# A change to a kernel

A Trainium2 kernel in raw Bass. Each change is traced through the code before it is run; then its result is given, and at the end why.

## The inputs

From the reference program:

~~~python
D_MODEL = 1024
BATCH = 1
SEQ = 256
DEPTH = 2
N_META = 16
BLOCK = 128
SSD_HEADS = 8
SSD_HEAD_DIM = 64
SSD_D = SSD_HEADS * SSD_HEAD_DIM
SSD_GROUPS = 2
SSD_STATE = 64
SSD_CONV = 4
SSD_CONV_DIM = SSD_D + 2 * SSD_GROUPS * SSD_STATE
FOX_HEADS = 4
FOX_HEAD_DIM = 64
FOX_D = FOX_HEADS * FOX_HEAD_DIM
MLA_HEADS = 4
MLA_Q_LORA = 256
MLA_KV_LORA = 128
MLA_NOPE = 64
MLA_ROPE = 32
MLA_V = 64
MLA_D = MLA_HEADS * MLA_V
ROPE_THETA = 10000.0
D_MIX = SSD_D + FOX_D + MLA_D
IN_SIZES = [SSD_D, SSD_CONV_DIM, SSD_HEADS,
            FOX_D, FOX_D, FOX_D, FOX_HEADS,
            MLA_Q_LORA, MLA_KV_LORA, MLA_ROPE]
N_IN = sum(IN_SIZES)
IN_SPLITS = [int(s) for s in np.cumsum(IN_SIZES)[:-1]]
D_FF = 2816
ALPHA = (2 * DEPTH) ** 0.25
BETA = (8 * DEPTH) ** -0.25
EPS = 1e-5
POOL_WIDTH = D_MODEL // 4
FOURIER_WIDTH = D_MODEL // 4
ATTN_WIDTH = D_MODEL // 2
POOL_WINDOWS = (2, 4, 8, 16)
N_POOL_GROUPS = len(POOL_WINDOWS)
POOL_GROUP_DIM = POOL_WIDTH // N_POOL_GROUPS
def setup_inputs(seed=0):
    out = dict(first_inputs(seed))
    for name, value in second_inputs(seed + 1).items():
        if name != "x":
            out[name + "_2"] = value
    return out
def setup_inputs(seed=0):
    import zlib
    import numpy as np
    out = dict(_drawn_inputs(seed))
    spreads = {}
    factors = {'conv_b': 3.887,
     'd_skip': 8.0,
     'ssd_norm_g': 5.646,
     'mla_q_norm_g': 8.0,
     'mla_kv_norm_g': 8.0,
     'lam_k1_2': 5.152,
     'lam_k2_2': 8.0}
    for name, (base, spread) in spreads.items():
        noise = np.random.default_rng([zlib.crc32(name.encode()), seed]).standard_normal(out[name].shape)
        drawn = base * np.exp(spread * noise) if base else spread * noise
        out[name] = __import__('jax').numpy.asarray(drawn.astype(out[name].dtype))
    for name, factor in factors.items():
        out[name] = (out[name] * factor).astype(out[name].dtype)
    return out
~~~

## The kernel

This version passes the check below. Parts that the changes do not touch are left out, as marked.

~~~python
from contextlib import ExitStack
import numpy as np
import concourse.bass as bass
from concourse import mybir
F32 = mybir.dt.float32
F32R = mybir.dt.float32r
BF16 = mybir.dt.bfloat16
ALU = mybir.AluOpType
ACT = mybir.ActivationFunctionType
AX_X = mybir.AxisListType.X
P = 128
D = 1024
KD = D // P
DEPTH = 2
SEQ = 256
N_META = 16
# ... lines 17 to 22 stand in the diff
ALPHA = (2 * DEPTH) ** 0.25
EPS1, EPS2 = 1e-5, 1e-6
# ... lines 25 to 27 left out
UP_PAIRS, DOWN_PAIRS = NF, KD
# ... lines 29 to 34 left out
CONV = 4
# ... lines 36 to 44 left out
OUT_T = [T1, T2]
# ... lines 46 to 50 left out
P1 = {}
# ... lines 52 to 55 left out
    P1[_name] = _n
    _n += _w
P1_W = _n
P2 = {}
# ... lines 60 to 62 left out
    P2[_name] = _n
# ... lines 64 to 66 left out
ATT_HEADS = 4
# ... lines 68 to 79 left out
def shape_constants():
# ... lines 81 to 113 left out
    for g, w in enumerate(POOL_WINDOWS):
        for t in range(256):
            lo, hi = max(t - w // 2, 0), min(t + w - w // 2, 256)
# ... lines 117 to 136 left out
        self.sem, self.per_layer, self.start = sem, per_layer, start
    def at(self, layer, n):
        return layer * self.per_layer + (n + self.start)
def build(nc, hidden0, w_up, w_down, w_in1, w_out1, w_in2, w_out2, prm1, prm2, consts, out):
    with ExitStack() as ctx:
        def sb(name, shape, dt=F32):
            return ctx.enter_context(nc.sbuf_tensor(name, shape, dt))
        def sem(name):
            return ctx.enter_context(nc.semaphore(name))
        def signal(name, per_layer, start=0):
            return Signal(sem(name), per_layer, start)
# ... lines 148 to 155 stand in the diff
        silu = sb("silu", [P, 2, T1])
        prod = sb("prod", [P, 2, T1])
        prm = sb("prm", [P, PRM_W])
# ... lines 159 to 170 stand in the diff
        scr = nc.alloc_sbuf_tensor_at("scratch", [P, SCRATCH], F32, offset=hid_at)
        ps = ctx.enter_context(nc.psum_tensor("ps", [P, 8, 512], F32))
# ... lines 173 to 182 left out
            return a
        def con(name, w=128, rows=slice(0, P)):
# ... lines 185 to 190 stand in the diff
        prm_in = sem("prm_in")
        prm_free = sem("prm_free")
# ... lines 193 to 198 left out
        x_ready = sem("x_ready")
# ... lines 200 to 215 left out
        xh_ready = sem("xh_ready")
# ... lines 217 to 263 left out
        cat_hi = signal("cat_hi", KD)
# ... lines 265 to 292 left out
        cat2_hi = signal("cat2_hi", KD)
# ... lines 294 to 334 left out
        FFN_T, UP_T, DOWN_T = FFN_PAIRS // 2, UP_PAIRS // 2, DOWN_PAIRS // 2
        SEC1 = {"ffn1": 0, "in": FFN_T, "out": FFN_T + IN1 // 4, "ffn2": FFN_T + IN1 // 4 + OUTB // 4}
        SEC2 = {"ffn1": 0, "in": FFN_T, "out": FFN_T + IN2 // 4, "ffn2": FFN_T + IN2 // 4 + OUTB // 4}
# ... lines 338 to 342 left out
        D_BANK, S_BANK, O_BANK = (2, 3, 6), (7, 6, 0), (1, 4, 5, 1)
# ... lines 344 to 349 left out
        def _(sp):
            def load_pair(j, src, width):
                sp.dma_start(raw[:, j, 0:2 * width], src).then_inc(raw_landed[j], 16)
# ... lines 353 to 381 left out
            for c in range(2):
                half = slice(c * KD // 2, (c + 1) * KD // 2)
                sp.wait_ge(out_ready, (c + 1) * KD // 2)
                sp.dma_start(out[:, half, :], pj[:, half, 0:T2]).then_inc(stored, 16)
            sp.wait_ge(stored, 32)
        @block.tensor
        def _(pe):
            mm = nc.tensor.matmul
            tr = nc.tensor.transpose
            def three(dst, j, cols, xa, xb, first, last):
                mm(dst, w_lo[:, j, cols], xa, start=first, stop=False)
# ... lines 393 to 410 stand in the diff
            def up(q, turn0, event, T, after_first):
                pe.wait_ge(up_free, q * NF + (CREDIT - 1))
                first_pair(turn0, event, 0, T)
                after_first()
                pe.wait_ge(up_free, q * NF + CREDIT)
                for u in range(2):
                    narrow_unit(turn0, 1, u, ps[:, 2 + u, 0:T], T)
                with pe.Fori(0, (UP_T - 1) // 2) as half:
                    for i in range(4):
                        f, j = half * 4 + (2 + i), i % 2
                        pe.wait_ge(up_free, q * NF + f + (CREDIT - 1))
                        for u in range(2):
                            narrow_unit(turn0 + half * 2 + (1 + i // 2), j, u, ps[:, 2 * j + u, 0:T], T)
            def mean(norm, T):
                pe.wait_ge(h_summed, norm + 1)
                mm(ps[:, 6, 0:T], con("onesD"), h_sum[:, 0:T], start=True, stop=False)
                pe.wait_ge(resid_ready, norm * KD + (KD + CREDIT))
                mm(ps[:, 6, 0:T], con("onesD"), h[:, KD - 1, T1 - T:T1], start=False, stop=True).then_inc(mean_ready, 1)
            def mean_square(sums, last_square, n_squares, T):
# ... lines 430 to 432 left out
                mm(ps[:, 7, 0:T], con("onesD"), pj[:, 2 * KD - 1, 0:T], start=False, stop=True).then_inc(var_ready, 1)
            def variance(l, n):
                mean_square(l * 3 + (n + 1), ln_sq, l * (3 * KD) + (n * KD + KD), T1 if n == 0 else OUT_T[l])
            def variance_chunks(l, T):
                for k in range(KD):
                    pe.wait_ge(ln_sq, l * (3 * KD) + (2 * KD + k + 1))
                    last = mm(ps[:, 7, 0:T], con("onesD"), pj[:, KD + k, 0:T], start=k == 0, stop=k == KD - 1)
                last.then_inc(var_ready, 1)
# ... lines 441 to 446 stand in the diff
                        for u in range(2):
                            if isinstance(it, int) and j == 0:
                                pe.wait_ge(hid_ready, q * NF + (u + 1) * HALF_F)
                            pe.wait_ge(lo_done, turn0 * 4 + it * 4 + (2 * j + u + 1))
                            for c in range(HALF_F):
# ... lines 452 to 458 stand in the diff
                    turn(it)
            def out_proj(turn0, event, resid, T):
                pe.wait_ge(resid_ready, resid * KD + CREDIT)
                first_pair(turn0, event, 4, T)
                for m in range(2, KD):
                    pe.wait_ge(resid_ready, resid * KD + (m - 1 + CREDIT))
                    narrow_unit(turn0 + m // 4, (m // 2) % 2, m % 2, ps[:, 4 + m % 2, 0:T], T)
            def tri_bank(bank, i):
                n, w = TILES[i][1], TRI_W[i]
                return ps[0:n, bank, TRI[i]:TRI[i] + w]
            def mixer1(l, turn0, event):
                def block(i):
                    if i >= 4:
                        pe.wait_ge(proj_scaled.sem, proj_scaled.at(l, i - 3))
                    narrow_unit(turn0 + i // 4, (i // 2) % 2, i % 2, ps[:, i % 4, 0:N1], N1)
                first_pair(turn0, event, 0, N1)
# ... lines 475 to 501 left out
                for i, (t, n) in enumerate(TILES):
                    c = P1["ukv"] + 2 * P
                    dst = ps[0:n, 5, 256 * i:256 * i + 256] if i < 2 else ps[0:n, 4, 0:256]
# ... lines 505 to 534 left out
                for i, (t, n) in enumerate(TILES):
                    for c in range(2):
                        bank, col = (7, 256 * i + P * c) if i < 2 else (6, P * c)
                        last = tr(ps[0:n, bank, col:col + P], pj[:, FV0 + c, t:t + n], ident)
                last.then_inc(vf_t.sem, 1)
                def ssd_d(hh):
# ... lines 541 to 544 left out
                    bank = D_BANK[hh % 3]
# ... lines 546 to 559 left out
                def att_s(n_):
# ... lines 561 to 566 left out
                    bank = S_BANK[n_ % 3]
                    hr = head_rows(n_)
                    for i in (2, 1, 0)[:3 - Q_FIRST[l]]:
                        t, n = QTILES[i]
                        c, kw = S_COL[i], KEYS[i]
                        dst = ps[0:n, bank, c:c + kw]
# ... lines 573 to 584 left out
                def att_t(n_):
# ... lines 586 to 588 left out
                    bank, p = 2 + n_ % 2, prob[:, n_ % 3, :]
# ... lines 590 to 599 left out
                def att_o(n_):
# ... lines 601 to 604 left out
                    if n_ == NH - 2:
                        pe.wait_ge(x_ready, (event + 1) * KD + 5)
# ... lines 607 to 638 left out
                pe.wait_ge(x_ready, (event + 1) * KD + (KD - 1))
            def mixer2(l, turn0, event, norm):
# ... lines 641 to 644 left out
                def att_s(hh):
                    bank = S2_BANK[hh]
                    if hh == 3:
                        pe.wait_ge(exp2_done.sem, exp2_done.at(l, 2))
                    for i in range(2):
                        for j in range(2):
                            dst = ps[:, bank + j, 256 * i:256 * i + T2]
# ... lines 652 to 684 left out
                for b in range(2):
                    dst = ps[:, 6, 256 * b:256 * b + T2]
# ... lines 687 to 729 left out
                def att_o(hh):
                    pe.wait_ge(at2_ready.sem, at2_ready.at(l, hh + 1))
                    dst = ps[:, 6 + hh // 2, 256 * (hh % 2):256 * (hh % 2) + T2]
# ... lines 733 to 752 left out
            for l in range(DEPTH):
                t0, q, e0, r0 = l * TURNS1, l * 2, l * 4, l * 3
                T = OUT_T[l]
                if l == 0:
                    up(q, t0 + SEC1["ffn1"], e0, T1, lambda: None)
                else:
                    up(q, t0 + SEC1["ffn1"], e0, N1, lambda: variance(l - 1, 2))
                pe.wait_ge(consts_in, 16)
                down(q, t0 + SEC1["ffn1"] + UP_T, r0, T1)
                mean(r0, T1)
                pe.wait_ge(prm_in, l * 16 + 16)
                mixer1(l, t0 + SEC1["in"], e0 + 1)
                out_proj(t0 + SEC1["out"], e0 + 2, r0 + 1, T)
                mean(r0 + 1, T)
                up(q + 1, t0 + SEC1["ffn2"], e0 + 3, T + 2, lambda: variance(l, 1))
                down(q + 1, t0 + SEC1["ffn2"] + UP_T, r0 + 2, T)
                mean(r0 + 2, T)
            variance_chunks(DEPTH - 1, T2)
            with pe.Fori(0, DEPTH) as l:
                t0, q, e0, r0 = l * TURNS2 + BLOCK2_TURN, l * 2 + 2 * DEPTH, l * 4 + EVENT2, l * 3 + 3 * DEPTH
                up(q, t0 + SEC2["ffn1"], e0, T2, lambda: rms_mean_square(l * 3))
                down(q, t0 + SEC2["ffn1"] + UP_T, r0, T2)
                pe.wait_ge(prm_in, l * 16 + (16 * DEPTH + 16))
                pe.wait_ge(consts_in, 32)
                mixer2(l, t0 + SEC2["in"], e0 + 1, l * 3 + 1)
                out_proj(t0 + SEC2["out"], e0 + 2, r0 + 1, T2)
                up(q + 1, t0 + SEC2["ffn2"], e0 + 3, T2, lambda: rms_mean_square(l * 3 + 2))
                down(q + 1, t0 + SEC2["ffn2"] + UP_T, r0 + 2, T2)
            rms_mean_square(3 * DEPTH)
        @block.scalar
        def _(act):
            fn = nc.scalar.activation
            def hi_unit(j, u, width):
                c = slice(u * width, (u + 1) * width)
                fn(w_hi[:, j, c], raw[:, j, c], ACT.Copy).then_inc(hi_done, 1)
            def split_hi(turn, j, width, wait_slot=True):
                act.wait_ge(raw_landed[j], turn * 16 + 16)
                if wait_slot:
                    act.wait_ge(unit_used, turn * 4 + (2 * j - 2 + START))
                for u in range(2):
                    hi_unit(j, u, width)
            def second_pair(turn, u):
                act.wait_ge(raw_landed[1], turn * 16 + 16)
                act.wait_ge(unit_used, turn * 4 + (u - 1 + START))
# ... lines 797 to 801 left out
            def up(q, turn0, T, biased):
                def turn(it, next_width):
                    first = isinstance(it, int) and it == 0
                    if first:
                        split_next(turn0, 1, W_NARROW)
                    for j in range(2):
                        if not first:
                            split_next(turn0 + it, j, W_NARROW if j == 0 else next_width)
                        act.wait_ge(gate_ready, q * NF + it * 2 + (j + 1))
                        bias = {"bias": wcol[:, 2 * j:2 * j + 1]} if biased else {}
                        fn(silu[:, j, 0:T], silu[:, j, 0:T], ACT.Silu, **bias).then_inc(silu_done, 1)
                turn(0, W_NARROW)
# ... lines 814 to 821 stand in the diff
                    dst, src = pj[:, KD + m, 0:T], h[:, m, T1 - T:T1]
                else:
                    dst, src = pj[:, bass.ds(m + KD, 1), 0:T], h[:, bass.ds(m, 1), T1 - T:T1]
                fn(dst, src, ACT.Square).then_inc(rms_sq, 1)
            def down(turn0, resid, rms, norm, T, gain=None):
                def turn(it, next_width):
                    for j in range(2):
                        split_next(turn0 + it, j, W_WIDE if j == 0 else next_width)
# ... lines 830 to 843 stand in the diff
            def out_proj(turn0, resid, rms, norm, T, gain=None):
                for p in range(OUTB // 2):
                    if p > 0:
                        split_next(turn0 + p // 2, p % 2, W_NARROW)
                    if p == OUTB // 2 - 1:
                        second_pair(turn0 + OUTB // 4, 0)
                        load_sqrt()
                    if rms:
                        for u in range(2):
# ... lines 853 to 859 stand in the diff
            def layer_norm(norm, gain, bias, next_turn, T):
                fn(x_hi[:, :, T:T + 2], par(P1, bias, 0, KD).rearrange("p (k a) -> p k a", a=1).broadcast_to([P, KD, 2]),
# ... lines 862 to 868 stand in the diff
            def mixer1(l, turn0):
                def pair(p, before=(), between=(), after=()):
# ... lines 871 to 875 left out
                    for i in (2 * p, 2 * p + 1):
                        act.wait_ge(proj_scaled.sem, proj_scaled.at(l, i + 1))
                        fn(pj[:, i, :], pj[:, i, :], ACT.Identity, bias=wblk[:, i:i + 1]).then_inc(proj_ready.sem, 1)
# ... lines 879 to 888 left out
                def latent_squares():
                    act.drain()
                    fn(lat_sq, pj[:, CKV:CKV + 3, :], ACT.Square).then_inc(mla_sq.sem, 1)
# ... lines 892 to 894 left out
                def seeds(c0):
                    act.drain()
                    for c in (c0, c0 + 1):
                        fn(xc[:, c, :], pj[:, XBC0 + c, :], ACT.Identity, bias=par(P1, "convb", c),
                           scale=par(P1, "convw", CONV * c + CONV - 1)).then_inc(conv_seed.sem, 1)
                def queries():
                    act.wait_ge(uq_done.sem, uq_done.at(l, 1))
                    fn(qn, ps[:, 6:8, 0:T1], ACT.Copy)
                    fn(qraw, ps[:, 4, 0:T1], ACT.Copy).then_inc(qn_ready.sem, 1)
                def silus():
# ... lines 905 to 907 left out
                    fn(pj[:, Z0:Z0 + 4, :], pj[:, Z0:Z0 + 4, :], ACT.Silu).then_inc(xc_ready.sem, 1)
# ... lines 909 to 944 left out
                def pt_copy(n_):
# ... lines 946 to 948 left out
                    fn(ptr[:, n_ % 2, 0:PT_META], ps[:, 2 + n_ % 2, 0:PT_META], ACT.Copy)
                    c = slice(PT_META if Q_FIRST[l] == 0 else PT_END1, PT_W)
                    fn(ptr[0:N_META, n_ % 2, c], ps[0:N_META, 2 + n_ % 2, c], ACT.Copy)\
                        .then_inc(pt_ready.sem, 1)
# ... lines 953 to 959 stand in the diff
                fn(std[:, :, :], ps[:, 4:6, 0:T1], ACT.Sqrt, bias=con("eps1", 1)).then_inc(ystd_ready.sem, 1)
                for n_ in range(NH):
                    pt_copy(n_)
                    if n_ + 2 < NH:
                        exps(n_ + 2)
# ... lines 965 to 971 stand in the diff
            def mixer2(l, turn0):
# ... lines 973 to 983 left out
                def token_major():
                    act.wait_ge(af_t.sem, af_t.at(l, 1))
                    fn(aftok, ps[:, 4:6, :], ACT.Copy).then_inc(af_ready.sem, 1)
                def token_sums():
                    act.wait_ge(uv_done.sem, uv_done.at(l, 1))
                    fn(uu, halves(7), ACT.Copy)
                    fn(vv, halves(4), ACT.Copy).then_inc(uv_ready.sem, 1)
                def feature_sums():
                    act.wait_ge(f2_done.sem, f2_done.at(l, 1))
                    fn(y4, halves(6), ACT.Copy).then_inc(f2_ready.sem, 1)
                def fourier_out():
                    act.wait_ge(f3_done.sem, f3_done.at(l, 1))
                    fn(pj[:, 2:4, 0:T2], halves(7), ACT.Copy).then_inc(four_cat.sem, 1)
# ... lines 997 to 1015 left out
                def at_copy(hh):
# ... lines 1017 to 1019 left out
                    fn(attn_t[:, hh % 2, :, :], halves(4 + hh % 2), ACT.Copy).then_inc(at2_ready.sem, 1)
# ... lines 1021 to 1023 left out
                def root_o(pair):
                    act.wait_ge(o2_ss.sem, o2_ss.at(l, pair + 1))
# ... lines 1026 to 1032 stand in the diff
                for k in range(4):
                    high(k)
# ... lines 1035 to 1051 left out
            for k in range(KD):
                fn(x_hi[:, k, 0:T1], h[:, k, :], ACT.Copy).then_inc(xh_first, 1)
            split_hi(0, 1, W_NARROW, wait_slot=False)
            for l in range(DEPTH):
                t0, q, r0 = l * TURNS1, l * 2, l * 3
# ... lines 1057 to 1062 left out
                mixer1(l, t0 + SEC1["in"])
                out_proj(t0 + SEC1["out"], r0 + 1, False, r0 + 1, T)
                layer_norm(r0 + 1, "ln2g", "ln2b", t0 + SEC1["ffn2"], T)
                up(q + 1, t0 + SEC1["ffn2"], T, True)
                down(t0 + SEC1["ffn2"] + UP_T, r0 + 2, False, r0 + 2, T)
                layer_norm(r0 + 2, "ln3g", "ln3b", t0 + TURNS1, T)
# ... lines 1069 to 1075 stand in the diff
                n0, s0 = l * 3 + NORM2, l * 3 + 1
                up(q, t0 + SEC2["ffn1"], T2, False)
                act.wait_ge(prm_in, l * 16 + (16 * DEPTH + 16))
                down(t0 + SEC2["ffn1"] + UP_T, r0, True, s0, T2, "mixg")
                second_pair(t0 + SEC2["in"], 1)
# ... lines 1081 to 1090 left out
        def _(dve):
            v = nc.vector
            def split_lo(turn, j, width):
                for u in range(2):
                    lo_unit(turn, j, u, width)
            def lo_unit(turn, j, u, width):
                dve.wait_ge(hi_done, turn * 4 + (2 * j + u + 1))
                c = slice(u * width, (u + 1) * width)
                v.tensor_tensor(w_lo[:, j, c], raw[:, j, c], w_hi[:, j, c].bitcast(F32), ALU.subtract)\
                    .then_inc(lo_done, 1)
# ... lines 1101 to 1106 stand in the diff
                        split_next(turn0, 1, W_NARROW)
                    for j in range(2):
                        if not first:
# ... lines 1110 to 1115 left out
                        v.tensor_tensor(silu[:, j, 0:T], gate[:, 0:T], rstd[:, 0:T], ALU.mult).then_inc(gate_ready, 1)
# ... lines 1117 to 1119 left out
                        v.scalar_tensor_tensor(out=half, in0=upb[:, 0:T], scalar=0.5, in1=rstd[:, 0:T],
                                               op0=ALU.mult, op1=ALU.mult).then_inc(up_free, 1)
                        dve.drain()
                        dve.wait_ge(silu_done, q * NF + it * 2 + (j + 1))
                        if biased:
                            v.scalar_tensor_tensor(out=half, in0=half, scalar=bias_up, in1=silu[:, j, 0:T],
                                                   op0=ALU.add, op1=ALU.mult)
                        else:
                            v.tensor_tensor(half, half, silu[:, j, 0:T], ALU.mult)
                        f = it * 2 + j
# ... lines 1130 to 1138 stand in the diff
                    turn(it, W_NARROW)
# ... lines 1140 to 1149 stand in the diff
                last = v.reciprocal(rstd[:, 0:T], std[:, 0, 0:T])
                if layer_norm:
                    last.then_inc(rstd_ready, 1)
                dve.drain()
            def resid(alpha, m, bank, T):
                c = slice(m, m + 1) if isinstance(m, int) else bass.ds(m, 1)
                dst = h[:, c, T1 - T:T1]
                v.scalar_tensor_tensor(out=dst, in0=dst, scalar=alpha, in1=ps[:, bank:bank + 1, 0:T],
                                       op0=ALU.mult, op1=ALU.add).then_inc(resid_ready, 1)
            def down(turn0, alpha, T, number=None, gain=None):
                def turn(it, next_width):
                    for j in range(2):
                        split_next(turn0 + it, j, W_WIDE if j == 0 else next_width)
# ... lines 1163 to 1169 stand in the diff
                        resid(alpha, it * 2 + j, 4 + j, T)
                with dve.Fori(0, DOWN_T - 1) as it:
# ... lines 1172 to 1178 stand in the diff
                        split_next(turn0 + p // 2, p % 2, W_NARROW)
                    for u in range(2):
                        if p == OUTB // 2 - 1 and u == 1:
                            lo_unit(turn0 + OUTB // 4, 1, 0, W_NARROW)
                        dve.wait_ge(unit_used, turn0 * 4 + (2 * p + u + 1 + START))
# ... lines 1184 to 1190 stand in the diff
                        .then_inc(centered, 1)
                dve.wait_ge(mean_ready, norm + 1)
                centre(0)
                centre(1)
                dve.wait_ge(xh_ready, norm * KD + 1)
                v.tensor_tensor(x_lo[:, :, T:T + 2],
# ... lines 1197 to 1211 stand in the diff
                def row_arguments():
                    dve.wait_ge(proj_ready.sem, proj_ready.at(l, MISC + 1))
                    v.tensor_scalar(row_u[ROWS, :], pj[ROWS, MISC, :], par(P1, "rowbias", rows=ROWS),
                                    par(P1, "rowsign", rows=ROWS), ALU.add, ALU.mult).then_inc(rows_u.sem, 1)
                    v.memset(row_cum[0:ROW0, :], 0.0)
                def row_sums():
# ... lines 1218 to 1223 left out
                    v.tensor_tensor_scan(row_cum[ROWS, :], con("one", 1, ROWS).broadcast_to([P - ROW0, T1]),
                                         row_u[ROWS, :], 0.0, ALU.mult, ALU.add).then_inc(rows_ready.sem, 1)
                def latents(half):
# ... lines 1227 to 1230 left out
                    for b in ((0, 1), (2,))[half]:
                        src, gain = (CQ0 + b, par(P1, "qg", b)) if b < 2 else (CKV, par(P1, "kvg"))
# ... lines 1233 to 1235 left out
                def rotate(dst, plain, bank, ready):
# ... lines 1237 to 1239 left out
                    v.tensor_tensor(dst, rot_t[:, 0, :], rot_t[:, 1, :], ALU.add).then_inc(ready.sem, 1)
# ... lines 1241 to 1262 left out
                def scale(i):
                    dve.wait_ge(unit_used, turn0 * 4 + (i + 1 + START))
                    v.tensor_copy(wblk[:, i:i + 1], ps[:, i % 4, T1:T1 + 1])
                    v.tensor_tensor(pj[:, i, :], ps[:, i % 4, 0:T1], rstd[:], ALU.mult).then_inc(proj_scaled.sem, 1)
# ... lines 1267 to 1293 left out
                def gate(c):
# ... lines 1295 to 1298 left out
                    v.tensor_tensor(xc[:, c, :], xc[:, c, :], pj[:, Z0 + c, :], ALU.mult).then_inc(yz_ready.sem, 1)
# ... lines 1300 to 1315 left out
                def maxima(n_):
# ... lines 1317 to 1321 left out
                    v.tensor_scalar(nmax[:, s, 0:3], amax[:, s, 0:3], -(MLA_SCALE if n_ < MLA_HEADS else FOX_SCALE),
                                    None, ALU.mult).then_inc(nm_ready.sem, 1)
                def normalise(n_):
# ... lines 1325 to 1328 left out
                    for i, (t, n) in list(enumerate(QTILES))[Q_FIRST[l]:]:
                        p = prob[0:n, s, S_COL[i]:S_COL[i] + KEYS[i]]
                        last = v.tensor_scalar(p, p, rsum[0:n, s, i:i + 1], None, ALU.mult)
                    last.then_inc(p_ready.sem, 1)
# ... lines 1333 to 1340 stand in the diff
                for n_ in range(NH):
                    if n_ + 2 < NH:
# ... lines 1343 to 1351 left out
                    if n_ in (1, 3):
                        for c in (n_ - 1, n_):
                            last = v.scalar_tensor_tensor(out=pj[:, c, :], in0=xc[:, c, :], scalar=par(P1, "ssdg", c),
                                                          in1=std[:, c // 2, :], op0=ALU.mult, op1=ALU.mult)
                        last.then_inc(ssd_cat.sem, 1)
                    if n_ in (3, 4):
                        cat_low(l, cat_hi, 2 * (n_ - 3), 2, OUT_T[l], T1 - OUT_T[l])
                    if n_ in (4, 5, 6):
                        o_low(n_ - 4)
                o_low(NH // 2 - 1)
            def mixer2(l, turn0):
                def lambda_dots():
                    v.tensor_tensor(prod[:, 0, 0:128], par(P2, "lamq", 0, 128), par(P2, "lamk", 0, 128), ALU.mult)
# ... lines 1365 to 1380 left out
                def maxima(hh):
                    dve.wait_ge(s2_ready.sem, s2_ready.at(l, hh + 1))
                    s, bank = hh % 2, S2_BANK[hh]
                    v.reduce_max(amax[:, s, :], ps[:, bank:bank + 2, :].rearrange("p j (i k) -> p (j i) k", i=2), AX_X)
                    dve.drain()
                    v.tensor_scalar(nmax[:, s, :], amax[:, s, :], -ATT_SCALE, None, ALU.mult).then_inc(nm2_ready.sem, 1)
# ... lines 1387 to 1402 left out
                def norm_o(hh):
# ... lines 1404 to 1407 left out
                    v.scalar_tensor_tensor(out=pj[:, 4 + hh, 0:T2],
                                           in0=ps[:, 6 + hh // 2, 256 * (hh % 2):256 * (hh % 2) + T2],
                                           scalar=g_lam[:, hh:hh + 1], in1=std4[:, hh, :],
                                           op0=ALU.mult, op1=ALU.mult).then_inc(att_cat.sem, 1)
                def scale(i):
# ... lines 1413 to 1432 left out
                difference(0)
                dve.wait_ge(v_t.sem, v_t.at(l, 1))
                v.tensor_copy(vtok, ps[:, 4:6, :]).then_inc(v_ready.sem, 1)
                maxima(2)
                difference(1)
                cat_low(l, cat2_hi, 0, 4, T2)
                maxima(3)
                difference(2)
                difference(3)
                split_lo(turn0 + IN2 // 4, 1, W_NARROW)
                for hh in range(ATT_HEADS):
                    norm_o(hh)
                    if hh > 0:
                        cat_low(l, cat2_hi, 4 + hh - 1, 1, T2)
                cat_low(l, cat2_hi, 4 + ATT_HEADS - 1, 1, T2)
            v.memset(small[:], 1.0)
            dve.nop().then_inc(up_free, CREDIT)
            dve.nop().then_inc(resid_ready, CREDIT)
            v.memset(rstd[:], 1.0)
            split_lo(0, 0, W_NARROW)
            dve.wait_ge(h_in, 16)
            for k in range(KD):
                dve.wait_ge(xh_first, k + 1)
                v.tensor_tensor(x_lo[:, k, 0:T1], h[:, k, :], x_hi[:, k, 0:T1].bitcast(F32), ALU.subtract)\
                    .then_inc(x_ready, 1)
            split_lo(0, 1, W_NARROW)
            for l in range(DEPTH):
                t0, q, r0 = l * TURNS1, l * 2, l * 3
# ... lines 1461 to 1466 left out
                mixer1(l, t0 + SEC1["in"])
                dve.wait_ge(h_ready, l * (3 * KD) + (KD + START))
                out_proj(t0 + SEC1["out"], ALPHA, T)
                layer_norm(r0 + 1, "ln2g", "ln2b", t0 + SEC1["ffn2"], T)
                up(q + 1, t0 + SEC1["ffn2"], T, True, (h_ready, l * (3 * KD) + (2 * KD + START)))
# ... lines 1472 to 1478 stand in the diff
                t0, q = l * TURNS2 + BLOCK2_TURN, l * 2 + 2 * DEPTH
                n0 = l * 3 + NORM2
                up(q, t0 + SEC2["ffn1"], T2, False, (prm_in, l * 16 + (16 * DEPTH + 16)))
                down(t0 + SEC2["ffn1"] + UP_T, 1.0, T2, n0, "mixg")
                lo_unit(t0 + SEC2["in"], 1, 1, W_NARROW)
# ... lines 1484 to 1493 left out
            for k in range(KD):
                v.scalar_tensor_tensor(out=pj[:, k, 0:T2], in0=h[:, k, T1 - T2:T1], scalar=par(P2, "nextg", k),
                                       in1=rstd[:, 0:T2], op0=ALU.mult, op1=ALU.mult).then_inc(out_ready, 1)
        @block.gpsimd
        def _(pool):
# ... lines 1499 to 1511 left out
            def residual(l, n, gain, bias, T):
                event = l * 4 + (1, 3, 4)[n]
                pool.wait_ge(x_ready, event * KD + KD)
# ... lines 1515 to 1518 left out
                for k in range(KD):
                    nc.gpsimd.tensor_scalar(h[:, k, T1 - T:T1], h[:, k, T1 - T:T1], par(P1, gain, k), par(P1, bias, k),
                                            ALU.mult, ALU.add).then_inc(h_ready, 1)
# ... lines 1522 to 1556 left out
            nc.gpsimd.tensor_copy(alibi[:], con("absd", 2 * T2 + ATT_HEADS * P)).then_inc(masks_ready, 1)
# ... lines 1558 to 1613 left out
        last = l == DEPTH - 1
# ... lines 1615 to 1651 left out
~~~

## The check

Each version is built for the chip and then run in the instruction-level simulator with its race detector on. The run must end, and the outputs must be finite and agree with the reference within bounds. A version can fail by a data race, a semaphore race, a deadlock, NaN or inf, wrong values, a read of memory that it has not written, or a refusal by the build. The simulator fills memory that was never written with NaN and refuses most reads of bytes that still belong to an earlier tile.

## Change 1, to the kernel above

~~~diff
--- before.py
+++ after.py
@@ -17,6 +17,7 @@
 T1 = SEQ + N_META
 T2 = SEQ
 N1 = T1 + 2
+X_PITCH = 288
 D_FF = 2816
 NF = D_FF // P
 HALF_F = NF // 2
@@ -148,8 +149,8 @@
         raw = sb("raw", [P, 2, 2 * W_WIDE])
         w_hi = sb("w_hi", [P, 2, 2 * W_WIDE], F32R)
         w_lo = sb("w_lo", [P, 2, 2 * W_WIDE], F32R)
-        x_hi = sb("x_hi", [P, KD, N1], F32R)
-        x_lo = sb("x_lo", [P, KD, N1], F32R)
+        x_hi_all = sb("x_hi", [P, KD * X_PITCH], F32R)
+        x_lo_all = sb("x_lo", [P, KD * X_PITCH], F32R)
         rstd = sb("rstd", [P, T1])
         h = sb("h", [P, KD, T1])
         pj = sb("pj", [P, IN1, T1])
@@ -159,12 +160,12 @@
         cst = sb("cst", [P, CC_W])
         std = sb("std", [P, 2, T1])
         h_sum = sb("h_sum", [P, T1])
-        sq_sum = sb("sq_sum", [P, T1])
+        sq_sum = h_sum
         small = sb("small", [P, 96])
         masks = sb("masks", [P, 3 * P], BF16)
         alibi = sb("alibi", [P, 2 * T2 + ATT_HEADS * P], BF16)
-        hid_hi = sb("hid_hi", [P, NF, T1], F32R)
-        hid_lo = sb("hid_lo", [P, NF, T1], F32R)
+        hid_hi_all = sb("hid_hi", [P, NF * T1], F32R)
+        hid_lo_all = sb("hid_lo", [P, NF * T1], F32R)
         HID_BYTES = NF * T1 * 4
         hid_at = nc.sbuf_base - 2 * HID_BYTES
         SCRATCH = 2 * NF * T1
@@ -185,6 +186,16 @@
             return cst[rows, CC[name]:CC[name] + w]
         def par(table, name, k=0, w=1, rows=slice(0, P)):
             return prm[rows, table[name] + k:table[name] + k + w]
+        def chunks(buffer, n, pitch):
+            return buffer[:, 0:n * pitch].rearrange("p (k t) -> p k t", k=n)
+        x_hi, x_lo = chunks(x_hi_all, KD, X_PITCH), chunks(x_lo_all, KD, X_PITCH)
+        xt_hi, xt_lo = chunks(x_hi_all, KD, T2), chunks(x_lo_all, KD, T2)
+        hid_hi, hid_lo = chunks(hid_hi_all, NF, T1), chunks(hid_lo_all, NF, T1)
+        hidt_hi, hidt_lo = chunks(hid_hi_all, NF, T2), chunks(hid_lo_all, NF, T2)
+        def x_of(T):
+            return (xt_hi, xt_lo) if T == T2 else (x_hi, x_lo)
+        def hid_of(T):
+            return (hidt_hi, hidt_lo) if T == T2 else (hid_hi, hid_lo)
         ident = con("ident")
         h_in = sem("h_in")
         consts_in = sem("consts_in")
@@ -393,18 +404,20 @@
                 mm(dst, w_hi[:, j, cols], xb, start=False, stop=False)
                 return mm(dst, w_hi[:, j, cols], xa, start=False, stop=last)
             def narrow_unit(turn, j, u, dst, T):
+                xa, xb = x_of(T)
                 pe.wait_ge(lo_done, turn * 4 + (2 * j + u + 1))
                 for k in range(KD):
                     c = u * W_NARROW + k * P
-                    last = three(dst, j, slice(c, c + P), x_hi[:, k, 0:T], x_lo[:, k, 0:T], k == 0, k == KD - 1)
+                    last = three(dst, j, slice(c, c + P), xa[:, k, 0:T], xb[:, k, 0:T], k == 0, k == KD - 1)
                 last.then_inc(unit_used, 1)
             def first_pair(turn, event, bank, T):
+                xa, xb = x_of(T)
                 pe.wait_ge(lo_done, turn * 4 + 2)
                 for k in range(KD):
                     pe.wait_ge(x_ready, event * KD + (k + 1))
                     for u in range(2):
                         c = u * W_NARROW + k * P
-                        last = three(ps[:, bank + u, 0:T], 0, slice(c, c + P), x_hi[:, k, 0:T], x_lo[:, k, 0:T],
+                        last = three(ps[:, bank + u, 0:T], 0, slice(c, c + P), xa[:, k, 0:T], xb[:, k, 0:T],
                                      k == 0, k == KD - 1)
                         if k == KD - 1:
                             last.then_inc(unit_used, 1)
@@ -441,6 +454,7 @@
             def rms_mean_square(norm):
                 mean_square(norm + 3 * DEPTH, rms_sq, norm * KD + KD, T2)
             def down(q, turn0, resid, T):
+                ha, hb = hid_of(T)
                 def turn(it):
                     for j in range(2):
                         pe.wait_ge(resid_ready, resid * KD + it * 2 + (j - 1 + CREDIT))
@@ -452,7 +466,7 @@
                                 f = u * HALF_F + c
                                 col = u * W_WIDE + c * P
                                 last = three(ps[:, 4 + j, 0:T], j, slice(col, col + P),
-                                             hid_hi[:, f, 0:T], hid_lo[:, f, 0:T], f == 0, f == NF - 1)
+                                             ha[:, f, 0:T], hb[:, f, 0:T], f == 0, f == NF - 1)
                             last.then_inc(unit_used, 1)
                 turn(0)
                 with pe.Fori(1, DOWN_T) as it:
@@ -814,8 +828,8 @@
                 with act.Fori(1, UP_T - 1) as it:
                     turn(it, W_NARROW)
                 turn(UP_T - 1, W_WIDE)
-            def high(table, gain, k, T):
-                fn(x_hi[:, k, 0:T], h[:, k, T1 - T:T1], ACT.Identity, scale=par(table, gain, k)).then_inc(xh_ready, 1)
+            def high(table, gain, k, T, N):
+                fn(x_of(N)[0][:, k, 0:T], h[:, k, T1 - T:T1], ACT.Identity, scale=par(table, gain, k)).then_inc(xh_ready, 1)
             def square(norm, resid, m, T):
                 act.wait_ge(resid_ready, resid * KD + (m + 1 + CREDIT))
                 if isinstance(m, int):
@@ -830,14 +844,14 @@
                         end = next_width == W_NARROW and j == 1
                         if end and rms:
                             for k in range(KD - 1):
-                                high(P2, gain, k, T)
+                                high(P2, gain, k, T, T2)
                         if end:
                             second_pair(turn0 + DOWN_T, 0)
                             load_sqrt()
                         if rms:
                             square(norm, resid, it * 2 + j, T)
                         if end and rms:
-                            high(P2, gain, KD - 1, T)
+                            high(P2, gain, KD - 1, T, T2)
                 with act.Fori(0, DOWN_T - 1) as it:
                     turn(it, W_WIDE)
                 turn(DOWN_T - 1, W_NARROW)
@@ -853,7 +867,7 @@
                             square(norm, resid, 2 * p + u, T)
                 if rms:
                     for k in range(KD):
-                        high(P2, gain, k, T)
+                        high(P2, gain, k, T, T2)
             def root(number, T, eps):
                 act.wait_ge(var_ready, number + 1)
                 fn(std[:, 0, 0:T], ps[:, 7, 0:T], ACT.Sqrt, bias=con(eps, 1)).then_inc(std_ready, 1)
@@ -862,7 +876,7 @@
                    ACT.Copy)
                 for k in range(KD):
                     act.wait_ge(centered, norm * KD + (k + 1))
-                    high(P1, gain, k, T)
+                    high(P1, gain, k, T, T + 2)
                     fn(pj[:, KD + k, 0:T], h[:, k, T1 - T:T1], ACT.Square).then_inc(ln_sq, 1)
                 second_pair(next_turn, 1)
                 root(norm, T, "eps1")
@@ -953,7 +967,7 @@
                 def o_high(pair):
                     act.wait_ge(o_ready.sem, o_ready.at(l, 2 * pair + 2))
                     T = OUT_T[l]
-                    fn(x_hi[:, 4 + pair, 0:T], ps[:, O_BANK[pair], T1 - T:T1], ACT.Copy).then_inc(cat_hi.sem, 1)
+                    fn(x_of(T)[0][:, 4 + pair, 0:T], ps[:, O_BANK[pair], T1 - T:T1], ACT.Copy).then_inc(cat_hi.sem, 1)
                 exps(0)
                 exps(1)
                 act.wait_ge(yss_ready.sem, yss_ready.at(l, 1))
@@ -965,7 +979,7 @@
                     if n_ in (2, 4):
                         act.wait_ge(ssd_cat.sem, ssd_cat.at(l, n_ // 2))
                         for k in (n_ - 2, n_ - 1):
-                            fn(x_hi[:, k, 0:OUT_T[l]], pj[:, k, T1 - OUT_T[l]:T1], ACT.Copy).then_inc(cat_hi.sem, 1)
+                            fn(x_of(OUT_T[l])[0][:, k, 0:OUT_T[l]], pj[:, k, T1 - OUT_T[l]:T1], ACT.Copy).then_inc(cat_hi.sem, 1)
                     if n_ in (4, 5, 6):
                         o_high(n_ - 4)
                 o_high(NH // 2 - 1)
@@ -1026,7 +1040,7 @@
                     fn(std4[:, 2 * pair:2 * pair + 2, :], halves(2 + pair), ACT.Sqrt, bias=con("eps2", 1))\
                         .then_inc(o2_std.sem, 1)
                 def high(k):
-                    fn(x_hi[:, k, 0:T2], pj[:, k, 0:T2], ACT.Copy).then_inc(cat2_hi.sem, 1)
+                    fn(xt_hi[:, k, 0:T2], pj[:, k, 0:T2], ACT.Copy).then_inc(cat2_hi.sem, 1)
                 exps(0)
                 exps(1)
                 act.wait_ge(pool_cat.sem, pool_cat.at(l, 1))
@@ -1069,7 +1083,7 @@
             for k in range(KD):
                 act.wait_ge(h_ready, (3 * DEPTH - 1) * KD + k + 1 + START)
                 fn(pj[:, KD + k, 0:T2], h[:, k, T1 - T2:T1], ACT.Square).then_inc(rms_sq, 1)
-                high(P1, "firstg", k, T2)
+                high(P1, "firstg", k, T2, T2)
             root(3 * DEPTH, T2, "eps2")
             with act.Fori(0, DEPTH) as l:
                 t0, q, r0 = l * TURNS2 + BLOCK2_TURN, l * 2 + 2 * DEPTH, l * 3 + 3 * DEPTH
@@ -1101,6 +1115,7 @@
             def split_next(turn, j, width):
                 split_lo(turn + j, 1 - j, width)
             def up(q, turn0, T, biased, *last_waits):
+                ha, hb = hid_of(T)
                 def turn(it, next_width):
                     first = isinstance(it, int) and it == 0
                     if first:
@@ -1130,9 +1145,9 @@
                         f = slice(f, f + 1) if isinstance(f, int) else bass.ds(f, 1)
                         src = prod[:, j:j + 1, 0:T]
                         dve.drain()
-                        v.tensor_copy(hid_hi[:, f, 0:T], src)
+                        v.tensor_copy(ha[:, f, 0:T], src)
                         dve.drain()
-                        v.tensor_tensor(hid_lo[:, f, 0:T], src, hid_hi[:, f, 0:T].bitcast(F32), ALU.subtract)\
+                        v.tensor_tensor(hb[:, f, 0:T], src, ha[:, f, 0:T].bitcast(F32), ALU.subtract)\
                             .then_inc(hid_ready, 1)
                 turn(0, W_NARROW)
                 with dve.Fori(1, UP_T - 1) as it:
@@ -1140,10 +1155,11 @@
                 for semaphore, value in last_waits:
                     dve.wait_ge(semaphore, value)
                 turn(UP_T - 1, W_WIDE)
-            def low(number, table, gain, k, T):
+            def low(number, table, gain, k, T, N):
+                xa, xb = x_of(N)
                 dve.wait_ge(xh_ready, number * KD + (k + 1))
-                v.scalar_tensor_tensor(out=x_lo[:, k, 0:T], in0=h[:, k, T1 - T:T1], scalar=par(table, gain, k),
-                                       in1=x_hi[:, k, 0:T].bitcast(F32), op0=ALU.mult, op1=ALU.subtract)\
+                v.scalar_tensor_tensor(out=xb[:, k, 0:T], in0=h[:, k, T1 - T:T1], scalar=par(table, gain, k),
+                                       in1=xa[:, k, 0:T].bitcast(F32), op0=ALU.mult, op1=ALU.subtract)\
                     .then_inc(x_ready, 1)
             def root(number, T, layer_norm=False):
                 dve.wait_ge(std_ready, number + 1)
@@ -1163,7 +1179,7 @@
                         end = next_width == W_NARROW and j == 1
                         if end and gain:
                             for k in range(KD - 1):
-                                low(number, P2, gain, k, T)
+                                low(number, P2, gain, k, T, T2)
                         if end:
                             lo_unit(turn0 + DOWN_T, 1, 0, W_NARROW)
                         dve.wait_ge(unit_used, turn0 * 4 + it * 4 + (2 * j + 2 + START))
@@ -1172,7 +1188,7 @@
                     turn(it, W_WIDE)
                 turn(DOWN_T - 1, W_NARROW)
                 if gain:
-                    low(number, P2, gain, KD - 1, T)
+                    low(number, P2, gain, KD - 1, T, T2)
             def out_proj(turn0, alpha, T, number=None, gain=None):
                 for p in range(OUTB // 2):
                     if p > 0:
@@ -1184,7 +1200,7 @@
                         resid(alpha, 2 * p + u, 4 + u, T)
                 if gain:
                     for k in range(KD):
-                        low(number, P2, gain, k, T)
+                        low(number, P2, gain, k, T, T2)
             def layer_norm(norm, gain, bias, next_turn, T):
                 def centre(k):
                     v.tensor_tensor(h[:, k, T1 - T:T1], h[:, k, T1 - T:T1], ps[:, 6, 0:T], ALU.subtract)\
@@ -1197,15 +1213,16 @@
                                 par(P1, bias, 0, KD).rearrange("p (k a) -> p k a", a=1).broadcast_to([P, KD, 2]),
                                 x_hi[:, :, T:T + 2].bitcast(F32), ALU.subtract)
                 for k in range(KD):
-                    low(norm, P1, gain, k, T)
+                    low(norm, P1, gain, k, T, T + 2)
                     if k + 2 < KD:
                         centre(k + 2)
                 lo_unit(next_turn, 1, 1, W_NARROW)
                 root(norm, T, True)
             def cat_low(l, hi, k0, n, T, first=0):
+                xa, xb = x_of(T)
                 for k in range(k0, k0 + n):
                     dve.wait_ge(hi.sem, hi.at(l, k + 1))
-                    v.tensor_tensor(x_lo[:, k, 0:T], pj[:, k, first:first + T], x_hi[:, k, 0:T].bitcast(F32),
+                    v.tensor_tensor(xb[:, k, 0:T], pj[:, k, first:first + T], xa[:, k, 0:T].bitcast(F32),
                                     ALU.subtract)\
                         .then_inc(x_ready, 1)
             def mixer1(l, turn0):
@@ -1333,8 +1350,9 @@
                 def o_low(pair):
                     dve.wait_ge(cat_hi.sem, cat_hi.at(l, 4 + pair + 1))
                     T = OUT_T[l]
-                    v.tensor_tensor(x_lo[:, 4 + pair, 0:T], ps[:, O_BANK[pair], T1 - T:T1],
-                                    x_hi[:, 4 + pair, 0:T].bitcast(F32), ALU.subtract).then_inc(x_ready, 1)
+                    xa, xb = x_of(T)
+                    v.tensor_tensor(xb[:, 4 + pair, 0:T], ps[:, O_BANK[pair], T1 - T:T1],
+                                    xa[:, 4 + pair, 0:T].bitcast(F32), ALU.subtract).then_inc(x_ready, 1)
                 maxima(0)
                 maxima(1)
                 normalise(0)
@@ -1472,7 +1490,7 @@
                 down(t0 + SEC1["ffn2"] + UP_T, ALPHA, T)
                 layer_norm(r0 + 2, "ln3g", "ln3b", t0 + TURNS1, T)
             for k in range(KD):
-                low(3 * DEPTH, P1, "firstg", k, T2)
+                low(3 * DEPTH, P1, "firstg", k, T2, T2)
             dve.drain().then_inc(prm_free, 1)
             root(3 * DEPTH, T2)
             with dve.Fori(0, DEPTH) as l:
~~~

### Trace

1. Hunks in order.
- `X_PITCH = 288` is new.
- `x_hi` and `x_lo` become flat `[P, 8*288]` buffers; `sq_sum` becomes `h_sum`; `hid_hi` and `hid_lo` become flat `[P, NF*T1]`.
- `chunks`, `x_of` and `hid_of` give two views of each buffer: x at pitch 288 or 256, hid at pitch 272 or 256. The pitch is chosen by `T == T2`.
- PE `narrow_unit`, `first_pair` and `down` read through the chosen view.
- ACT `high` takes an extra N. The `high` calls in `down`, `out_proj` and the first norm of block 2 pass T2; `layer_norm` passes T + 2.
- ACT `o_high`, the mixer1 cat copies and the mixer2 `high` write the view of their T.
- DVE `up` writes hid through `hid_of(T)`; `low`, `cat_low` and `o_low` use `x_of`.
- Semaphores and PSUM banks do not change.

2. Space. x grows by 2 * 8 * (288 - 274) * 4 = 896 bytes per partition, and `sq_sum` gives back 272 * 4 = 1088. The total shrinks. hid keeps NF * 272 * 4 bytes each, so `hid_at = nc.sbuf_base - 2 * HID_BYTES` still names the start of `hid_hi`, provided these two are still the last allocations, as the printed order shows. This closes.

3. View bounds. `chunks(x_hi_all, KD, T2)` takes columns 0 to 2047 of 2304. N1 = 274 fits in 288. `hidt_hi` takes 22 * 256 = 5632 of 5984 columns. Each access keeps dim 0 as partitions and a unit inner step, and every offset is a multiple of 4 bytes, so the alignment rule for operands holds. This closes.

4. Do writer and reader choose the same view? Layer 0 uses T of 272 and 274, always pitch 288. Layer 1 ffn1 and the in-projection use 274: pitch 288, written by layer 0's last norm with N = 274. Layer 1 out_proj has T = 256: pitch 256 on PE, and `x_of(OUT_T[l])` on ACT and DVE. Layer 1 ffn2 reads T + 2 = 258: pitch 288, written with `T + 2`. Block 2 uses T2 throughout. DVE `up(q + 1, ..., T, True, ...)` writes `hid_of(256)` and PE `down(q + 1, ..., T)` reads the same. The views agree.

5. The two views overlap, so each switch needs the old readers to be finished. Switch A is in layer 1, from the in-projection (288) to the cat writes (256). The cat copies wait `ssd_cat` and `o_ready`, which derive from projected values. `scale(i)` waits `unit_used` for block i before `proj_scaled`. Some links are in left-out lines, but attention outputs and SSD outputs depend on the projections as data. Nothing printed speaks against this switch.

6. Switch B is in layer 1, from out_proj (256) to `layer_norm(r0 + 1, ...)` (288). `high(P1, gain, k, T, T + 2)` waits `centered`. DVE `centre` follows `dve.wait_ge(mean_ready, norm + 1)`. PE's `mean` waits `resid_ready` for all of KD, and each `resid` follows the wait on `unit_used` of its unit. All eight units have finished before these chunk writes, and before the DVE write of `x_lo[:, :, T:T + 2]`, which stands behind the same wait.

7. One write stands before that wait. The first statement of ACT `layer_norm` is `fn(x_hi[:, :, T:T + 2], par(P1, bias, 0, KD)...`, with ACT.Copy, and the loop with `act.wait_ge(centered, ...)` comes after it. What orders it behind PE? In the old layout with T = 256 it wrote columns 256 and 257 of each chunk while out_proj read columns 0 to 255 of each chunk, so no bytes were shared and no wait was needed.

8. Now `x_hi` has pitch 288 and T = 256. Chunk 0 writes flat columns 256 and 257, chunk 1 writes 544 and 545, chunk 2 writes 832 and 833, chunk 6 writes 1984 and 1985, and chunk 7 writes 2272 and 2273. out_proj reads `xt_hi[:, k, 0:256]` at flat 256k to 256k + 255. Columns 256 and 257 are columns 0 and 1 of xt chunk 1; 544 and 545 are columns 32 and 33 of chunk 2; 1984 and 1985 lie in chunk 7. Seven of the eight pairs hit bytes that every out_proj unit reads. Only chunk 7's pair falls outside.

9. Which waits has ACT passed by then? The DVE wait `turn0 * 4 + (2 * p + u + 1 + START)` before the resid of unit 2p + u shows that `turn0*4 + n + START` means n units done. `OUTB // 2` pairs cover KD = 8 units, so OUTB = 8 and `OUTB // 4` = 2. At p = 3, `second_pair(turn0 + 2, 0)` waits `unit_used >= (turn0 + 2) * 4 + (0 - 1 + START)`, which is turn0*4 + 7 + START: seven units done. The slot that `split_hi(turn0 + 2, 0)` reuses requires six. The next such wait, `second_pair(next_turn, 1)`, would require eight, but it stands after the tail write and after the `centered` loop.

10. Could another wait cover unit 8? In `out_proj` for block 1, `rms` is False, so `square` with its `resid_ready` wait does not run, nor does the `high` loop. `raw_landed[1]` concerns a weight load into `raw`; its gating lines are left out. A raw slot is free once its own halves are split, which happens before the matmuls of those weights, so it need not imply unit 8. The body of `load_sqrt()` is left out; it is called at the same place in `down`, before the last `square` waits. The old layout gave it no reason to wait for unit 8.

11. PE's last trip is m = 7: `pe.wait_ge(resid_ready, resid * KD + (6 + CREDIT))`, then `narrow_unit(..., ps[:, 5, 0:T], T)`, with 24 matmuls over xt chunks 0 to 7. ACT is released by unit 7's `unit_used` increment, splits one weight unit and issues the tail copy. PE may still be reading, or be about to start, chunks 1 to 7. The engines run independently unless a semaphore stands between them, as the Trainium skill's architecture page states. This is a write against a read with no order. An early tail would also replace mixed activations by the norm bias in the product for m = 7.

12. Remaining places. In layer 0, T = 272 writes columns 272 and 273 at pitch 288, and out_proj reads 0 to 271 in the same view: disjoint. The tail of layer 1's third norm follows `down`, which reads hid and not x, and ffn2's `up` reads of x at pitch 288 are finished. The switch to `high(P1, "firstg", ...)` waits `h_ready`; pool `residual` waits `x_ready` for all KD, so the DVE reads of x_hi are complete.

13. `sq_sum = h_sum`: PE reads `h_sum` in `mean` before `mean_ready`, and the layer-norm squares follow `centered`, hence `mean_ready`. The Pool writes are in left-out lines, but sums of those squares come later. The next `h_sum` follows another projection or FFN. No fault is visible there.

14. Weighing. The printed lines show one fault: the unguarded ACT tail copy into `x_hi[:, :, 256:258]` in layer 1 against PE's eighth out_proj unit reading `xt_hi`. It comes before any output is compared, and a race detector meets it from the missing order. Wrong values would be its consequence. The forecast is a data race; the one doubt is a wait hidden in `load_sqrt`.

Verdict before the run: it fails with a data race (chance of passing: 6 in 100).

### Result

The version failed with a data race.

~~~text
RaceCondition: Single-core race (core 0)
WRITE(x_hi) without proper synchronization with prior op READ(x_hi) which is PE instruction #6620, but this WRITE is only synchronized with PE instructions through #6614.
Prior Instruction I-4963 :  PE Matmult out=[dt.float32@ps_set+2560:[[4096, 128], [1, 256]]] in=[dt.float32r@x_hi_set+256:[[2304, 128], [1, 256]], dt.float32r@w_hi_set+3968:[[5632, 128], [1, 128]]] start_tensor_calc=False stop_tensor_calc=False tile_size=(128, 128) tile_position=(0, 0) 
Current Instruction I-9093 : ACT Activation out=[dt.float32r@x_hi_set+256:[[2304, 128], [288, 8], [1, 2]]] in=[dt.float32@prm_set+24:[[1380, 128], [1, 8], [0, 2]], 0, 1, 0] func=ActivationFunctionType.Copy 
~~~

## Trying a fix

Steps 7 to 11 found it: Activation I-9093 is the tail copy, its start 256 lies in xt_hi chunk 1, and PE #6620 reads that chunk into bank 5 for m = 7, six matmuls past #6614, unit 7's last. The tail needs a wait covering unit 8.

~~~diff
--- before.py
+++ after.py
@@ -873,4 +873,5 @@
                 fn(std[:, 0, 0:T], ps[:, 7, 0:T], ACT.Sqrt, bias=con(eps, 1)).then_inc(std_ready, 1)
             def layer_norm(norm, gain, bias, next_turn, T):
+                act.wait_ge(centered, norm * KD + 1)
                 fn(x_hi[:, :, T:T + 2], par(P1, bias, 0, KD).rearrange("p (k a) -> p k a", a=1).broadcast_to([P, KD, 2]),
                    ACT.Copy)
~~~

The first `centered` increment follows `mean_ready`, which PE raises after all eight units, so the tail copy now follows every read of `xt_hi`. The loop already made this wait next, and `centre(0)` needs nothing from the tail, so no deadlock arises and no count changes. DVE still reads the tail after the first `xh_ready`. Later view switches and the shared `h_sum` have printed guards, but their left-out lines keep some risk of a hidden second fault. Chance of passing: 88 in 100.

The patched version passed the check.

The pass confirms that waiting for the first `centered` increment cures the fault with all pitch 256 views kept; no chip ran it. Given up is the tail copy's head start on centring, also in layer 0, where the bytes were disjoint. "the shared `h_sum` have printed guards" is false in part: Pool's writes of it are left out. "#6614, unit 7's last" holds only if waits take no instruction number. The printed lines show no other place to mend.

## Why change 1 failed

A write on one engine that may meet another engine's read of the same bytes needs a semaphore between them. The rule comes from the message, and the Trainium skill's architecture page calls such access a real hazard, so a chip could multiply bias values into the last unit (not run). Before the change the layout protected the copy: it held columns 256 and 257 of each 274-wide chunk, and `out_proj` read 0 to 255.

The trace in hindsight. Steps 7 to 9 decided it: the tail copy precedes the `centered` waits, its columns fall in seven chunks of the pitch 256 view, and ACT knows of only seven units. One detail of step 4 is false: the in-projection of layer 1 does not read what layer 0's last norm wrote. `mixer1` is given event `e0 + 1`, one set of KD `x_ready` counts after ffn1's `e0`, so its x is written anew after `down` and `mean(r0, T1)`, in a call that is left out. The fault does not depend on this. Step 10 left open the body of `load_sqrt()` and the gating of `raw_landed[1]`; the failing run settles that neither orders unit eight before the copy. Steps 5, 12 and 13 rested partly on left-out lines. The patched version keeps switches A and B, the later view switches and the shared `h_sum`, so its pass exercises them, but clears them only for the checker.

To carry over. When one buffer gets two views of different pitch, recompute in flat columns every write that relied on lying beyond the rows being read, above all small tail writes issued before the phase's first wait. Check that some wait that the writing engine passes before such a write covers the final reader.
